# Sample-head attention scores computed from float32r high/low splits of q and k, with new split buffers and a smaller DMA scratch area

A Trainium2 kernel in raw Bass, reviewed for correctness before it was run.

## The reference

~~~python
import math
import jax, jax.numpy as jnp
from jax import lax
import numpy as np
D_MODEL = 1024
BATCH = 1
SEQ = 128
DEPTH = 2
DEC_BATCH = 1
DEC_SEQ = 512
PAST_LEN = 128
GRID_W = 64
D_MIX = D_MODEL
D_ATTN = D_MIX // 2
D_CONV = D_MIX - D_ATTN
N_HEADS = 4
HEAD_DIM = D_ATTN // (2 * N_HEADS)
V_DIM = 2 * HEAD_DIM
CONV_W = 3
D_FF = 2816
ROPE_BASE = 10000.0
EPS = 1e-6
Q_BLOCK = 128
N_MOD = 6
D_IN = 3 * D_ATTN + 3 * D_CONV
SPLITS = (D_ATTN, 2 * D_ATTN, 3 * D_ATTN, 3 * D_ATTN + D_CONV, 3 * D_ATTN + 2 * D_CONV)
kernel_name = 'hybrid_diffattn_shortconv_dit_step'
def _rmsnorm(x, g):
    xf = x.astype(jnp.float32)
    r = lax.rsqrt(jnp.mean(xf * xf, axis=-1, keepdims=True) + EPS)
    return (xf * r).astype(x.dtype) * g
def _dwconv3(u, w):
    up = jnp.pad(u, ((0, 0), (1, 1), (0, 0)))
    return up[:, :-2] * w[0] + up[:, 1:-1] * w[1] + up[:, 2:] * w[2]
def _grid_angles(n_tok):
    rows = n_tok // GRID_W
    row = jnp.repeat(jnp.arange(rows, dtype=jnp.float32), GRID_W)
    col = jnp.tile(jnp.arange(GRID_W, dtype=jnp.float32), rows)
    n_freq = HEAD_DIM // 4
    inv = ROPE_BASE ** (-jnp.arange(n_freq, dtype=jnp.float32) / n_freq)
    return row[:, None] * inv[None], col[:, None] * inv[None]
def _rot_axis(x, ang):
    half = x.shape[-1] // 2
    cos = jnp.cos(ang)[None, :, None, None, :].astype(x.dtype)
    sin = jnp.sin(ang)[None, :, None, None, :].astype(x.dtype)
    x1, x2 = x[..., :half], x[..., half:]
    return jnp.concatenate([x1 * cos - x2 * sin, x2 * cos + x1 * sin], axis=-1)
def _rope_2d(x, ang_row, ang_col):
    h = HEAD_DIM // 2
    return jnp.concatenate([_rot_axis(x[..., :h], ang_row), _rot_axis(x[..., h:], ang_col)], axis=-1)
def _diff_attention(q, k, v, lam):
    bsz, lq = q.shape[:2]
    nb = lq // Q_BLOCK
    qb = q.reshape(bsz, nb, Q_BLOCK, N_HEADS, 2, HEAD_DIM).transpose(1, 0, 2, 3, 4, 5)
    scale = HEAD_DIM ** -0.5
    def block(qblk):
        s = jnp.einsum('bqhsd,bkhsd->bhsqk', qblk, k).astype(jnp.float32) * scale
        p = jax.nn.softmax(s, axis=-1)
        a = p[:, :, 0] - lam * p[:, :, 1]
        return jnp.einsum('bhqk,bkhe->bqhe', a.astype(v.dtype), v)
    o = lax.map(block, qb)
    return o.transpose(1, 0, 2, 3, 4).reshape(bsz, lq, N_HEADS, V_DIM)
def setup_inputs(seed: int = 0) -> dict:
    key = jax.random.key(seed)
    ks = jax.random.split(key, 24)
    f32 = jnp.float32
    nrm = lambda k, shape, s: jax.random.normal(k, shape, f32) * s
    return {
        'x_prompt': nrm(ks[0], (BATCH, SEQ, D_MODEL), 1.0),
        'x_sample': nrm(ks[1], (DEC_BATCH, DEC_SEQ, D_MODEL), 1.0),
        'cache_k': nrm(ks[2], (DEC_BATCH, DEPTH, PAST_LEN, N_HEADS, 2, HEAD_DIM), 1.0),
        'cache_v': nrm(ks[3], (DEC_BATCH, DEPTH, PAST_LEN, N_HEADS, V_DIM), 1.0),
        'c': nrm(ks[4], (DEC_BATCH, D_MODEL), 1.0),
        'c_ctx': nrm(ks[5], (D_MODEL,), 1.0),
        'w_mod': nrm(ks[6], (DEPTH, D_MODEL, N_MOD * D_MODEL), D_MODEL ** -0.5),
        'b_mod': nrm(ks[7], (DEPTH, N_MOD * D_MODEL), 0.02),
        'norm1_g': 1.0 + nrm(ks[8], (DEPTH, D_MODEL), 0.02),
        'w_in': nrm(ks[9], (DEPTH, D_MODEL, D_IN), D_MODEL ** -0.5),
        'q_norm_g': 1.0 + nrm(ks[10], (DEPTH, HEAD_DIM), 0.02),
        'k_norm_g': 1.0 + nrm(ks[11], (DEPTH, HEAD_DIM), 0.02),
        'lambda_q1': nrm(ks[12], (DEPTH, HEAD_DIM), 0.1),
        'lambda_k1': nrm(ks[13], (DEPTH, HEAD_DIM), 0.1),
        'lambda_q2': nrm(ks[14], (DEPTH, HEAD_DIM), 0.1),
        'lambda_k2': nrm(ks[15], (DEPTH, HEAD_DIM), 0.1),
        'subln_g': 1.0 + nrm(ks[16], (DEPTH, V_DIM), 0.02),
        'conv_w': nrm(ks[17], (DEPTH, CONV_W, D_CONV), CONV_W ** -0.5),
        'conv_norm_g': 1.0 + nrm(ks[18], (DEPTH, D_CONV), 0.02),
        'w_out': nrm(ks[19], (DEPTH, D_MIX, D_MODEL), D_MIX ** -0.5),
        'norm2_g': 1.0 + nrm(ks[20], (DEPTH, D_MODEL), 0.02),
        'w_up': nrm(ks[21], (DEPTH, D_MODEL, 2 * D_FF), D_MODEL ** -0.5),
        'ffn_conv_w': nrm(ks[22], (DEPTH, CONV_W, 2 * D_FF), CONV_W ** -0.5),
        'w_down': nrm(ks[23], (DEPTH, D_FF, D_MODEL), D_FF ** -0.5),
    }
def reference(x_prompt, x_sample, cache_k, cache_v, c, c_ctx, w_mod, b_mod, norm1_g, w_in,
              q_norm_g, k_norm_g, lambda_q1, lambda_k1, lambda_q2, lambda_k2, subln_g,
              conv_w, conv_norm_g, w_out, norm2_g, w_up, ffn_conv_w, w_down):
    def layer(l, x, cvec, ctx_kv, ang):
        m = (jax.nn.silu(cvec) @ w_mod[l] + b_mod[l])[..., None, :]
        sh1, sc1, g1, sh2, sc2, g2 = jnp.split(m, N_MOD, axis=-1)
        h = _rmsnorm(x, norm1_g[l]) * (1 + sc1) + sh1
        bsz, n = x.shape[:2]
        q, k, v, bg, cg, xc = jnp.split(h @ w_in[l], SPLITS, axis=-1)
        q = _rmsnorm(q.reshape(bsz, n, N_HEADS, 2, HEAD_DIM), q_norm_g[l])
        k = _rmsnorm(k.reshape(bsz, n, N_HEADS, 2, HEAD_DIM), k_norm_g[l])
        v = v.reshape(bsz, n, N_HEADS, V_DIM)
        if ang is None:
            k_all, v_all = k, v
        else:
            q = _rope_2d(q, *ang)
            k = _rope_2d(k, *ang)
            k_all = jnp.concatenate([ctx_kv[0], k], axis=1)
            v_all = jnp.concatenate([ctx_kv[1], v], axis=1)
        lam_init = 0.8 - 0.6 * math.exp(-0.3 * l)
        f = lambda a: a.astype(jnp.float32)
        lam = (jnp.exp(jnp.sum(f(lambda_q1[l]) * f(lambda_k1[l])))
               - jnp.exp(jnp.sum(f(lambda_q2[l]) * f(lambda_k2[l]))) + lam_init)
        o = _diff_attention(q, k_all, v_all, lam)
        o = (_rmsnorm(o, subln_g[l]) * (1.0 - lam_init)).reshape(bsz, n, D_ATTN)
        y = _rmsnorm(bg * _dwconv3(cg * xc, conv_w[l]), conv_norm_g[l])
        x = x + g1 * (jnp.concatenate([o, y], axis=-1) @ w_out[l])
        h2 = _rmsnorm(x, norm2_g[l]) * (1 + sc2) + sh2
        a, b = jnp.split(_dwconv3(h2 @ w_up[l], ffn_conv_w[l]), 2, axis=-1)
        x = x + g2 * ((jax.nn.silu(a) * b) @ w_down[l])
        return x, k, v
    xp = x_prompt
    ks_new, vs_new = [], []
    for l in range(DEPTH):
        xp, k_l, v_l = layer(l, xp, c_ctx, None, None)
        ks_new.append(k_l)
        vs_new.append(v_l)
    y_prompt = xp
    new_k = jnp.stack(ks_new, axis=1)
    new_v = jnp.stack(vs_new, axis=1)
    ang = _grid_angles(x_sample.shape[1])
    xs = x_sample
    for l in range(DEPTH):
        xs, _, _ = layer(l, xs, c, (cache_k[:, l], cache_v[:, l]), ang)
    y_sample = xs
    return (y_prompt, y_sample, new_k, new_v)
_drawn_inputs = setup_inputs
def setup_inputs(seed=0):
    import zlib
    import numpy as np
    out = dict(_drawn_inputs(seed))
    spreads = {}
    factors = {'norm1_g': 2.932,
     'q_norm_g': 8.0,
     'lambda_q1': 3.171,
     'lambda_q2': 4.166,
     'lambda_k2': 5.615,
     'subln_g': 6.35,
     'conv_norm_g': 5.401,
     'norm2_g': 3.163}
    for name, (base, spread) in spreads.items():
        noise = np.random.default_rng([zlib.crc32(name.encode()), seed]).standard_normal(out[name].shape)
        drawn = base * np.exp(spread * noise) if base else spread * noise
        out[name] = __import__('jax').numpy.asarray(drawn.astype(out[name].dtype))
    for name, factor in factors.items():
        out[name] = (out[name] * factor).astype(out[name].dtype)
    return out
~~~

## The kernel before

This version passed the check below.

Parts that the change does not touch are left out, as marked.

~~~python
import math
from contextlib import ExitStack
import concourse.bass as bass
import numpy as np
from concourse import mybir
F32 = mybir.dt.float32
F32R = mybir.dt.float32r
ALU = mybir.AluOpType
ACT = mybir.ActivationFunctionType
AX = mybir.AxisListType
ds = bass.ds
P = 128
D = 1024
KT = D // P
DEPTH = 2
SEQ, DEC, PAST = 128, 512, 128
NH, HD, VD = 4, 64, 128
D_ATTN = D_CONV = 512
FF = 2816
NMOD = 6
GRID_W = 64
EPS = 1e-6
SCALE = HD ** -0.5
T = 644
HALF = T // 2
C_PROMPT, C_SAMPLE = 1, 130
TOK_TILES = [C_PROMPT] + [C_SAMPLE + P * i for i in range(DEC // P)]
NT = len(TOK_TILES)
PIECES = [(C_PROMPT, SEQ, 0, C_PROMPT, 0), (C_SAMPLE, HALF - C_SAMPLE, 0, C_SAMPLE, 1),
          (HALF, C_SAMPLE + DEC - HALF, 1, 0, 1)]
TILE_CUTS = [(t, max(c0, h * HALF) - c0, min(c0 + P, (h + 1) * HALF) - max(c0, h * HALF), h, max(c0 - h * HALF, 0))
             for t, c0 in enumerate(TOK_TILES) for h in range(2) if max(c0, h * HALF) < min(c0 + P, (h + 1) * HALF)]
B_RMS = [(5, 6), (5, 6), (3, 4)]
B_SUM, C_SUM = 6, 400
N_KEY = PAST + DEC
TILE_SEQ = [0] + [1] * (DEC // P)
K_PROMPT, K_PAST, K_SAMPLE = 0, SEQ, SEQ + PAST
UC = 256
SLOT = KT * UC
QC, KH = 512, KT // 2
C_U, O_U, G_U = 6, 12, 16
N_SPLIT = 18
SPLIT_SLOT = N_SPLIT // 2
N_GATE = FF // P
CLASSIC = [0, 6]
N_CLASSIC = len(CLASSIC)
CHUNKS = [6, 6, 5, 5]
CH0 = [0, 6, 12, 17]
S_LAYER = N_GATE - N_CLASSIC
FIRST = 1
HELD = CLASSIC[1]
BLK = KH * P
DW = 2 * P
MOD_PRE = 8
MOD_LAYER = 24
RAW_SLOT = N_SPLIT // 2
RAW_PRE = 0
MOD_PRE_G, MOD_LAYER_G = MOD_PRE // 2, MOD_LAYER // 2
NORM1, MIXN = 2 * KT, 2 * 4
NORMED = NORM1 + MIXN
LAG = 3
QUAD = 32
LAST = DEPTH - 1
POOL_FULL = 2
GAP_A = [10] * LAST + [6]
# ... lines 66 to 78 left out
ORDER = [load_order(l) for l in range(DEPTH)]
# ... lines 80 to 88 left out
BANKS = [(0, 1, 2), (3, 4, 5)]
B_GATE = [[(0, 1), (5, 6)], [(2, 3), (4, 7)]]
# ... lines 91 to 105 left out
S_GATES = [g for g in range(N_GATE) if g not in CLASSIC]
# ... lines 107 to 120 left out
V_FT = 2 * FF // P
V_N = V_FFN + 3 * V_FT
ROUNDS = NH * NT
HALVES = 24
N_SMALL = 8
N_ROWS = 10
YT_BANKS = [6, 7, 0, 1, 3, 4, 2, 5, 6, 7]
YT_EARLY = 3
YT_WAITS = {0: 4, 2: 6, 4: 7, NT: KT}
OT_BANKS = [2, 3, 4, 0, 1]
MOD_BANK = 7
PRE_SLOT = {0: 0, 4: 2, 1: 1, 5: 3, 2: 4, 6: 5, 3: 6, 7: 7}
# ... lines 133 to 136 left out
LAM_INIT = [0.8 - 0.6 * math.exp(-0.3 * i) for i in range(DEPTH)]
def hybrid_step(nc, x_prompt, x_sample, cache_k, cache_v, c_sample, c_ctx, w_mod, b_mod, norm1_g, w_in, q_norm_g,
# ... lines 139 to 141 left out
    with ctx:
        def sb(name, shape, dt=F32, scope=None):
            return (scope or ctx).enter_context(nc.sbuf_tensor(name, shape, dt))
        def sem(name):
            return ctx.enter_context(nc.semaphore(name))
# ... lines 147 to 185 left out
        mix = ExitStack()
        h_hi = sb("h_hi", [P, KT, T], F32R, scope=mix)
        h_lo = sb("h_lo", [P, KT, T], F32R, scope=mix)
        first = ExitStack()
        mod_q = sb("mod_q", [P, 4, SLOT], scope=first)
        first.close()
        aT = sb("aT", [P, N_KEY], scope=mix)
        rope_q = sb("rope_q", [P, 2, 2, 4, HD], scope=mix)
        qT = sb("qT", [P, NH, NT * P], scope=mix)
        kT = sb("kT", [P, NH, K_SAMPLE + DEC], scope=mix)
        v = sb("v", [P, 6, D_ATTN], scope=mix)
        pair = ExitStack()
        mod_p = sb("mod_p", [P, 2, SLOT], scope=pair)
        pair.close()
        cgb = sb("cgb", [P, 2, T], scope=mix)
        tap = tmp
        y = sb("y", [P, 4, T], scope=mix)
        sb("pair_rest", [P, 2 * SLOT - 6 * T], scope=mix)
        norm = ExitStack()
        hn = sb("hn", [P, 4, T], scope=norm)
        norm.close()
        prep = ExitStack()
        qraw = sb("qraw", [P, 2, D_ATTN], scope=prep)
        qn = sb("qn", [P, NT, D_ATTN], scope=prep)
        rt = sb("rt", [P, 2, D_ATTN], scope=prep)
        kc = sb("kc", [P, D_ATTN], scope=prep)
        prep.close()
        stage = ExitStack()
        xin = sb("xin", [P, NT, D], scope=stage)
        stage.close()
        att = ExitStack()
        probs = sb("probs", [P, 2, 2, N_KEY], scope=att)
        o = sb("o", [P, ROUNDS, VD], scope=att)
        att.close()
        mix.close()
        last_out = ExitStack()
        yo = sb("yo", [P, NT, D], scope=last_out)
# ... lines 223 to 247 left out
        ps = ctx.enter_context(nc.psum_tensor("ps", [P, 8, 512], F32))
# ... lines 249 to 255 left out
        whi_f, wlo_f = (t[:, :, :].rearrange("p b n -> p (b n)") for t in (w_hi, w_lo))
        whi_b, wlo_b = (t.rearrange("p (b n) -> p b n", n=BLK) for t in (whi_f, wlo_f))
        hb_hi, hb_lo = (t[:, :, :, :].rearrange("p k s n -> p k (s n)") for t in (hc_hi, hc_lo))
        hfv = hfull[:, :, :].rearrange("p k (h n) -> p k h n", h=2)
        mf = modv[:, :, :, :].rearrange("p v t s -> p (v t s)")
        raw_full = [sem("raw_full0"), sem("raw_full1")]
        pre_full = [sem("pre_full%d" % u) for u in range(MOD_PRE)]
        hi_done = [sem("hi_done0"), sem("hi_done1")]
        split_full = [sem("split_full0"), sem("split_full1")]
        unit_done = [sem("unit_done0"), sem("unit_done1")]
        mod_used = sem("mod_used")
        row_read, modT_full, mod_ready = sem("row_read"), sem("modT_full"), sem("mod_ready")
        c_in, small_in, rows_in, rope_full, xp_in, kv_in, out_done = (
            sem(s) for s in ("c_in", "small_in", "rows_in", "rope_full", "xp_in", "kv_in", "out_done"))
        part_in = [sem("part_in0"), sem("part_in1")]
        part_hi, part_lo = sem("part_hi"), sem("part_lo")
        id_in, rows_copied, halves_ready = sem("id_in"), sem("rows_copied"), sem("halves_ready")
        xs_in = [sem("xs_in0"), sem("xs_in1")]
        bank3_first = sem("bank3_first")
        sq_added, y_out = sem("sq_added"), sem("y_out")
        const_ready, silu_c, setup_full, setup_read = (sem("const_ready"), sem("silu_c"), sem("setup_full"),
                                                       sem("setup_read"))
        lam_ready, lam_exp, cT_ready = sem("lam_ready"), sem("lam_exp"), sem("cT_ready")
        xT_full, xT_read = sem("xT_full"), sem("xT_read")
        x_ready, sq_ready, ssq_ready = sem("x_ready"), sem("sq_ready"), sem("ssq_ready")
        stat_full, rms_ready = sem("stat_full"), sem("rms_ready")
        sum_ready = sem("sum_ready")
        diag_ready, rb_full = sem("diag_ready"), sem("rb_full")
        tmp_ready, hh_ready, h_ready = sem("tmp_ready"), sem("hh_ready"), sem("h_ready")
        qkv_full, qkv_read, qsq_ready, qsum_ready, qrms_ready, qk_ready, qkT_full, qkT_read, v_ready = (
            sem(s) for s in ("qkv_full", "qkv_read", "qsq_ready", "qsum_ready", "qrms_ready", "qk_ready",
                             "qkT_full", "qkT_read", "v_ready"))
        nk_out = sem("nk_out")
        conv_full, cg_read, xb_read = sem("conv_full"), sem("cg_read"), sem("xb_read")
        qk_full, max_ready, exp_done, a_ready, aT_full, aT_ready, pv_full, o_read = (
            sem(s) for s in ("qk_full", "max_ready", "exp_done", "a_ready", "aT_full", "aT_ready", "pv_full",
                             "o_read"))
# ... lines 293 to 330 left out
        def _(sp):
# ... lines 332 to 367 left out
            for l in range(DEPTH):
# ... lines 369 to 389 left out
                def mod_pair(h):
                    if h == 6:
                        sp.wait_ge(o_read, ROUNDS * (l + 1))
                    elif h == 7:
                        sp.wait_ge(mix_ready, MIXN * (l + 1))
# ... lines 395 to 402 left out
                def gap_first():
                    sp.wait_ge(o_read, ROUNDS * (l + 1))
                    if l < LAST:
                        free_of_mod(2 * 9)
# ... lines 407 to 485 left out
                def down_block(c, q):
# ... lines 487 to 497 left out
                    sp.dma_start(raw[:, q % 2, 0:CHUNKS[c] * DW].rearrange("p (t n) -> p t n", n=DW),
                                 w_down_v[:, k0:k0 + CHUNKS[c], q * DW:(q + 1) * DW]).then_inc(dn_full[q % 2], 16)
                for c in range(len(CHUNKS)):
                    for g in s_gates(c):
# ... lines 502 to 587 left out
        def _(pe):
# ... lines 589 to 667 left out
            def pre_sum(h):
                for u in range(2):
                    mod_sum(None, h, u, None)
            def x_sample(ks):
                for k in ks:
                    bank = (2 + k) % 5
# ... lines 674 to 707 left out
            mm(ps[:, 1, 0:256], ones[0:1, :], brow[0:1, 512:768], start=True, stop=True)
            mm(ps[:, 0, :], ones[0:1, :], brow[0:1, 0:512], start=True, stop=True).then_inc(setup_full, 1)
            pe.wait_ge(cT_ready, 1)
            for u in range(2):
# ... lines 712 to 716 left out
            for l in range(DEPTH):
# ... lines 718 to 804 left out
                for p in range(1, 3):
                    pe.wait_ge(split_full[0], l * SPLIT_SLOT + 2 + p)
                    for t in range(NT):
# ... lines 808 to 811 left out
                        if t:
                            pe.wait_ge(qkT_read, 11 * l + NT * (p - 1) + t)
                        elif p > 1:
                            pe.wait_ge(qkT_read, 11 * l + NT * (p - 1) + 1)
                        for s in range(4):
                            ins = nc.tensor.transpose(ps[:, 6 - t % 2, s * P:(s + 1) * P],
# ... lines 818 to 826 left out
                    if i % 4 == 0:
                        pe.wait_ge(split_full[b], usable(l, n))
                    if i >= 2:
                        j = i - 2
                        if (j // 4) % 3 == 0:
                            pe.wait_ge(cg_read, 8 * l + (4 * (j // 12) + j % 4 + 1))
                        else:
                            pe.wait_ge(xb_read, 16 * l + (8 * (j // 12) + (j % 12) - 4 + 1))
                    ins = gemm(ps[:, h, 0:HALF], b, KT, UC, tile * P,
                               lambda k: h_hi[:, k, h * HALF:(h + 1) * HALF],
                               lambda k: h_lo[:, k, h * HALF:(h + 1) * HALF])
                    ins.then_inc(unit_done[b] if i % 4 == 3 else conv_full, 1)
                def qk_scores(i):
                    hd, t = divmod(i, NT)
                    if i:
                        pe.wait_ge(exp_done, ROUNDS * l + i)
                    else:
                        pe.wait_ge(qkT_read, 11 * l + 11)
                    for s in range(2):
                        if t == 0:
                            parts, k0 = [(0, SEQ)], K_PROMPT
                        else:
                            parts, k0 = ([(512, N_KEY), (0, 512)], [(384, N_KEY), (0, 384)])[s], K_PAST
                        for j, (a, e) in enumerate(parts):
                            if s and j:
                                pe.wait_ge(bank3_first, (ROUNDS - NH) * l + (hd * (NT - 1) + t))
                            ins = mm(scores[:, s * N_KEY + a:s * N_KEY + e],
                                     qT[s * HD:(s + 1) * HD, hd, t * P:(t + 1) * P],
                                     kT[s * HD:(s + 1) * HD, hd, k0 + a:k0 + e], start=True, stop=True)
                            if s == 0 and j == 0 and t:
                                ins.then_inc(bank3_first, 1)
                    ins.then_inc(qk_full, 1)
                def key_tiles(i):
                    return [0] if i % NT == 0 else [1, 2, 3, 4, 5]
                def transposes(i):
                    pe.wait_ge(a_ready, ROUNDS * l + (i + 1))
                    if i:
                        pe.wait_ge(aT_ready, ROUNDS * l + i)
                    for j in range(len(key_tiles(i))):
                        ins = nc.tensor.transpose(probsT[:, j * P:(j + 1) * P], probs[:, i % 2, 0, j * P:(j + 1) * P],
                                                  ident[:, :])
                    ins.then_inc(aT_full, 1)
                def pv(i):
                    pe.wait_ge(aT_ready, ROUNDS * l + (i + 1))
                    if i:
                        pe.wait_ge(o_read, ROUNDS * l + i)
                    else:
                        pe.wait_ge(mod_ready, MOD_LAYER_G * l + (MOD_PRE_G + 6))
                    tiles, hd = key_tiles(i), i // NT
# ... lines 876 to 900 left out
                def out_unit(n, b):
                    def chain(j, h, k0=0, k1=KT):
                        wh, wl = (half[:, b, :].rearrange("p (t n) -> p t n", n=UC)[:, :, j * P:(j + 1) * P]
                                  for half in (w_hi, w_lo))
# ... lines 905 to 926 left out
                    else:
                        for j in range(2):
# ... lines 929 to 938 left out
                            if l < LAST:
                                if n == 1 and j == 0:
                                    mod_turn(l, 6)
                                elif n == 1:
                                    pair_sum(7)
                pe.wait_ge(o_read, ROUNDS * l + ROUNDS)
                for n in range(4):
                    pe.wait_ge(split_full[n % 2], usable(l, O_U + n))
# ... lines 947 to 991 left out
                def up_gate(g):
# ... lines 993 to 1028 left out
                    product(6, T4, bx, False)
                def down(c, m, k0, k1):
                    kf, b = CHUNKS[c], m // 2 % 2
                    wh, wl = (half[:, b, 0:kf * DW].rearrange("p (t n) -> p t n", n=DW)[
# ... lines 1033 to 1075 left out
        def _(act):
            A = nc.scalar.activation
            def rows(l, h):
# ... lines 1079 to 1082 left out
                else:
                    act.wait_ge(mod_used, MOD_LAYER * l + (MOD_PRE + 2 * h + 2))
                    if l and h == 1:
                        act.wait_ge(modT_full, MOD_LAYER_G * l + (MOD_PRE_G + 1))
                A(mod_row[:, :], ps[:, sum_bank(l, h), :], ACT.Copy).then_inc(row_read, 1)
            act.wait_ge(const_ready, 1)
            act.dma_start(crow[0:KT, :], c_ctx.rearrange("(t n) -> t n", n=P)).then_inc(c_in, 16)
# ... lines 1090 to 1119 left out
            def split_hi_of(l, n, i=None, size=SLOT):
# ... lines 1121 to 1123 left out
                if l and n < 2:
                    act.wait_ge(dn_done, dm(l - 1, len(CHUNKS) - 1, 5 + 2 * n) + 1)
                A(w_hi[:, b, 0:size], raw[:, b, 0:size], ACT.Copy).then_inc(hi_done[b], 1)
            def second_part_hi():
                act.wait_ge(part_in[1], 16)
                A(w_hi[:, 0, 2 * QC:4 * QC], raw[:, 0, 2 * QC:4 * QC], ACT.Copy).then_inc(hi_done[0], 1)
            act.wait_ge(setup_full, 3)
            A(vecs[:, 1, :], ps[:, 6, 0:V_N], ACT.Copy)
            act.wait_ge(setup_full, 4)
            A(qkg[:, :, :, :].rearrange("p a l n -> p (a l n)"), ps[:, 1, 0:256], ACT.Copy)
            A(lamb[:, :, :, :].rearrange("p a l n -> p (a l n)"), ps[:, 0, :], ACT.Copy).then_inc(rows_copied, 1)
            rows(None, 0)
            for j in range(2):
                act.wait_ge(part_in[0], 16)
                A(w_hi[:, 0, j * QC:(j + 1) * QC], raw[:, 0, j * QC:(j + 1) * QC], ACT.Copy).then_inc(part_hi, 1)
            for l in range(DEPTH):
                def split_hi(n, i=None, size=SLOT):
# ... lines 1141 to 1171 left out
                def qk_copy(n):
# ... lines 1173 to 1181 left out
                    act.wait_ge(qkT_full, 11 * l + (n + 1))
                    A(dst, ps[:, bank, :].rearrange("p (s n) -> p s n", n=P), ACT.Copy).then_inc(qkT_read, 1)
                def item(p, t):
                    if t < NT - 1:
# ... lines 1186 to 1190 left out
                    if n >= 2:
                        act.wait_ge(qk_ready, 2 * NT * l + (n - 1))
                    A(qraw[:, n % 2, :], ps[:, t, :], ACT.Copy).then_inc(qkv_read, 1)
                    if l == 0 and n == NT - 1:
                        for j in range(1, 3):
# ... lines 1196 to 1201 left out
                for p in range(3):
# ... lines 1203 to 1208 left out
                        split_hi(2 * p + 2)
                    for t in range(2 if p == 0 else 0, NT):
                        if t == NT - 1 and p:
                            rows(l, 2 * p + 1)
                        if t == 2 and p == 0 and l == 0:
                            rows(l, 1)
                        if t == NT - 1 and p == 0:
                            qk_copy(0)
                        if t == NT - 1:
                            split_hi(2 * p + 3)
                        if p < 2:
                            item(p, t)
                            continue
                        if t < NT - 1:
                            act.wait_ge(qkv_full, 12 * l + (4 * p + t + 1))
                        else:
                            act.wait_ge(unit_done[1], done(l, 2 * p + 1))
                        A(v[:, t + (t > 0), :], ps[:, t, :], ACT.Copy).then_inc(v_ready, 1)
                for i in range(HALVES):
                    unit, tile, h = i // 4, (i % 4) // 2, i % 2
                    if unit % 3 == 0:
                        if i == 12:
                            act.wait_ge(xb_read, 16 * l + 8)
                        if i % 4 == 3:
                            act.wait_ge(unit_done[unit % 2], done(l, C_U + unit))
                        else:
                            act.wait_ge(conv_full, 18 * l + (3 * unit + i % 4 + 1))
                        A(cgb[:, tile, h * HALF:(h + 1) * HALF], ps[:, h, 0:HALF], ACT.Copy).then_inc(cg_read, 1)
                    if 1 <= i < ROUNDS + 1:
                        w = P if (i - 1) % NT == 0 else N_KEY
                        act.wait_ge(aT_full, ROUNDS * l + i)
                        A(aT[:, 0:w], probsT[:, 0:w], ACT.Copy).then_inc(aT_ready, 1)
                    if i < ROUNDS:
                        w = P if i % NT == 0 else N_KEY
                        if i == 0:
                            act.wait_ge(nk_out, 16 * l + 16)
                            act.wait_ge(out_done, 16 * l + 16)
                        act.wait_ge(max_ready, ROUNDS * l + (i + 1))
                        for s in range(2):
                            ins = A(probs[:, i % 2, s, 0:w], scores[:, s * N_KEY:s * N_KEY + w], ACT.Exp,
# ... lines 1249 to 1251 left out
                    if 2 <= i < ROUNDS + 2:
                        r = i - 2
                        act.wait_ge(pv_full, ROUNDS * l + (r + 1))
                        A(o[:, r, :], ps[:, 7, 0:VD], ACT.Copy)
                        A(junk[:, :], ps[:, 7, 0:VD], ACT.Square, accum_out=ssq_o[:, r:r + 1]
# ... lines 1257 to 1300 left out
                def h_high(k):
# ... lines 1302 to 1304 left out
                    base = k // KH * T
                    A(hb_hi[:, k % KH, base:base + T], hfull[:, k, :], ACT.Copy).then_inc(hh2_ready, 1)
                for k in range(KT):
                    h_full(k)
# ... lines 1309 to 1312 left out
                def combo_hi(part, kh, h, order):
                    act.wait_ge(tsum_ready, 4 * l + order)
                    A(t_part(part, 0), hfv[:, KH * kh:KH * (kh + 1), h, :], ACT.Copy).then_inc(thi_ready, 1)
                def gate_copy(j):
                    act.wait_ge(unit_done[j], done(l, G_U + j))
# ... lines 1318 to 1333 left out
                def centre(g, s):
# ... lines 1335 to 1342 left out
                    u = ub_held if g == HELD else ub
                    A(cen[:, s, :], u[:, s, :], ACT.Copy, scale=vecs[:, l, w:w + 1]).then_inc(cen_ready, 1)
                def silu(g):
                    act.wait_ge(taps_ready, 2 * (N_GATE * l + g) + 1)
                    A(cen[:, 0, :], cen[:, 0, :], ACT.Silu).then_inc(silu_ready, 1)
                def gate_hi(g):
# ... lines 1349 to 1352 left out
                    if g == FIRST + 1:
                        act.wait_ge(t_ready, 4 * l + 4)
                    A(gg[:, g - CH0[c], 0, :], gt[:, :], ACT.Copy).then_inc(gh_ready, 1)
                def up_split_hi(g, i):
                    n, c = su(l, g), chunk_of(g)
# ... lines 1358 to 1363 left out
                    if i == 3:
                        b = a22_block(g)
                        act.wait_ge(blk_full[b], loaded(l, g, b))
                        A(whi_f[:, 6 * BLK:7 * BLK], raw_f[:, b * BLK:(b + 1) * BLK], ACT.Copy).then_inc(up_hi[3], 1)
                        return
                    src = raw_b[:, 2 * i:2 * (i + 1), :]
# ... lines 1370 to 1376 left out
                    else:
                        act.wait_ge(sum_full[4], summed(l, g))
                        act.wait_ge(sum5_ready, su(l, g) + 1)
                    A(whi_b[:, 2 * i:2 * (i + 1), :], src, ACT.Copy).then_inc(up_hi[i], 1)
                def down_split_hi(c, q):
                    n = su(l, s_gates(c)[-1])
# ... lines 1383 to 1387 left out
                    w = CHUNKS[c] * DW
                    A(w_hi[:, q % 2, 0:w], raw[:, q % 2, 0:w], ACT.Copy).then_inc(dn_hi[q % 2], 1)
                def snapshot(g, dst, bank, product, read, ready):
                    n = su(l, g)
                    act.wait_ge(prod_done, 7 * n + product)
                    act.wait_ge(read, n)
                    A(dst[:, :], ps[:, bank, 0:HALF], ACT.Copy).then_inc(ready, 1)
                combo_hi(T1, 0, 0, 1)
                up_split_hi(FIRST, 0)
# ... lines 1397 to 1467 left out
        def _(dve):
            V = nc.vector
# ... lines 1470 to 1513 left out
            for k in range(KT):
                dve.wait_ge(xT_full, k + 3)
                V.tensor_copy(x[:, k, C_SAMPLE:C_SAMPLE + DEC], ps[:, (2 + k) % 5, :]).then_inc(xT_read, 1)
                if k == 2:
                    dve.wait_ge(setup_full, 1)
# ... lines 1519 to 1539 left out
            def split_lo_of(l, n, i=None, size=SLOT):
                b = n % 2
                dve.wait_ge(hi_done[b], at(l * SPLIT_SLOT + (n // 2 + 1), i))
                V.tensor_tensor(w_lo[:, b, 0:size], raw[:, b, 0:size], w_hi[:, b, 0:size].bitcast(F32),
                                ALU.subtract).then_inc(split_full[b], 1)
            dve.wait_ge(rows_copied, 1)
            for l in range(DEPTH):
# ... lines 1547 to 1554 left out
            def first_part_lo(j):
                dve.wait_ge(part_hi, j + 1)
                V.tensor_tensor(w_lo[:, 0, j * QC:(j + 1) * QC], raw[:, 0, j * QC:(j + 1) * QC],
                                w_hi[:, 0, j * QC:(j + 1) * QC].bitcast(F32), ALU.subtract).then_inc(part_lo, 1)
            first_part_lo(0)
            first_post(0)
            for l in range(DEPTH):
                def split_lo(n, i=None, size=SLOT):
                    split_lo_of(l, n, i, size)
                def gains(vec, gain_col, k0=0, k1=KT):
                    V.scalar_tensor_tensor(out=gain[:, k0:k1, :], in0=modv[:, vec + 1, k0:k1, :], scalar=1.0,
                                           in1=vecs[:, l, gain_col + k0:gain_col + k1].unsqueeze(2).broadcast_to(
# ... lines 1567 to 1569 left out
                def second_part_lo():
                    dve.wait_ge(hi_done[0], 1)
                    part = slice(2 * QC, 4 * QC)
                    V.tensor_tensor(w_lo[:, 0, part], raw[:, 0, part], w_hi[:, 0, part].bitcast(F32), ALU.subtract
                                    ).then_inc(split_full[0], 1)
                def norm_pair(k0):
                    def scaled(i, pieces):
                        for c0, n, h, p0, s in pieces:
# ... lines 1578 to 1600 left out
                    dve.drain()
                def norm_tiles(k0, k1):
                    dve.wait_ge(rb_full, 3 * NT * l + NT)
                    for i in range(k0, k1 + 1):
# ... lines 1605 to 1613 left out
                        if i >= k0 + 1:
                            k = i - 1
                            for s, (c0, n) in enumerate(((C_PROMPT, SEQ), (C_SAMPLE, DEC))):
                                dve.wait_ge(hh_ready, NORMED * l + 2 * k + s + 1)
                                V.scalar_tensor_tensor(
                                    out=h_lo[:, k, c0:c0 + n], in0=hn[:, k % 4, c0:c0 + n],
                                    scalar=modv[:, 0, k, s:s + 1], in1=h_hi[:, k, c0:c0 + n].bitcast(F32),
                                    op0=ALU.add, op1=ALU.subtract).then_inc(h_ready, 1)
                    dve.drain()
                def rope_tables():
# ... lines 1624 to 1701 left out
                        if t == 0:
                            V.tensor_tensor(groups(qn[:, 0, :]), groups(q),
                                            qkg[:, p, l, :].unsqueeze(1).broadcast_to([P, 8, HD]), ALU.mult
                                            ).then_inc(qk_ready, 1)
                            continue
                        V.tensor_tensor(groups(rt[:, 0, :]), groups(q),
                                        rope_q[:, p, 0, t - 1, :].unsqueeze(1).broadcast_to([P, 8, HD]), ALU.mult)
                        for m in range(2):
                            def member(ap, m):
                                return ap.rearrange("p (a m n) -> p a m n", m=2, n=16)[:, :, m, :]
                            sn = member(rope_q[:, p, 1, t - 1, :], m).unsqueeze(1).broadcast_to([P, 8, 2, 16])
                            V.tensor_tensor(member(rt[:, 1, :], m).rearrange("p (g a) n -> p g a n", a=2),
                                            member(q, 1 - m).rearrange("p (g a) n -> p g a n", a=2), sn, ALU.mult)
                        dve.drain()
                        V.tensor_tensor(qn[:, t, :], rt[:, 0, :], rt[:, 1, :], ALU.add).then_inc(qk_ready, 1)
                    if p == 2:
                        split_lo(7)
                mod_post(l, 5)
                for i in range(HALVES):
                    unit, tile, h = i // 4, (i % 4) // 2, i % 2
                    pair, kind = divmod(unit, 3)
                    if 1 <= i < ROUNDS + 1:
                        r = (i - 1) % 2
                        w = P if (i - 1) % NT == 0 else N_KEY
                        dve.wait_ge(exp_done, ROUNDS * l + i)
                        V.reciprocal(rec[:, r, :], sums[:, r, :])
                        dve.drain()
                        V.tensor_tensor(rec[:, r, 1:2], rec[:, r, 1:2], neglam[:, l:l + 1], ALU.mult)
                        V.tensor_scalar(probs[:, r, 0, 0:w], probs[:, r, 0, 0:w], rec[:, r, 0:1], None, ALU.mult)
                        dve.drain()
                        V.scalar_tensor_tensor(out=probs[:, r, 0, 0:w], in0=probs[:, r, 1, 0:w],
                                               scalar=rec[:, r, 1:2], in1=probs[:, r, 0, 0:w], op0=ALU.mult,
                                               op1=ALU.add).then_inc(a_ready, 1)
                    if i == ROUNDS + 2:
                        dve.wait_ge(orms_ready, l + 1)
                        V.reciprocal(ssq_o[:, :], ssq_o[:, :])
                        dve.drain()
# ... lines 1739 to 1745 left out
                            dve.wait_ge(conv_full, 18 * l + (3 * unit + i % 4 + 1))
                        cols = slice(h * HALF, (h + 1) * HALF)
                    z = cgb[:, tile, :]
                    if kind == 1:
                        dve.wait_ge(cg_read, 8 * l + (4 * pair + i % 4 + 1))
                        V.tensor_tensor(z[:, cols], ps[:, h, 0:HALF], z[:, cols], ALU.mult).then_inc(xb_read, 1)
                    elif kind == 2:
                        k = 2 * pair + tile
                        V.tensor_tensor(y[:, k, cols], ps[:, h, 0:HALF], tap[:, tile, cols], ALU.mult
                                        ).then_inc(xb_read, 1)
                    if i < ROUNDS:
                        w = P if i % NT == 0 else N_KEY
                        dve.wait_ge(qk_full, ROUNDS * l + (i + 1))
                        V.reduce_max(mx[:, i % 2, :],
                                     scores[:, 0:2 * N_KEY].rearrange("p (s n) -> p s n", s=2)[:, :, 0:w], AX.X)
                        dve.drain()
                        V.tensor_scalar(nbias[:, i % 2, :], mx[:, i % 2, :], -SCALE, None, ALU.mult
                                        ).then_inc(max_ready, 1)
                    if unit and i % 4 == (2 if kind == 1 else 1):
                        split_lo(C_U + unit + 1)
                    if kind == 1 and h:
                        def cw(j):
                            w = V_CONV + 4 * j + 2 * pair + tile
                            return vecs[:, l, w:w + 1]
                        dve.drain()
                        V.tensor_scalar(tap[:, tile, :], z, cw(1), None, ALU.mult)
                        for j, off in ((0, 0), (2, 2)):
                            dve.drain()
                            V.scalar_tensor_tensor(out=tap[:, tile, 1:T - 1], in0=z[:, off:off + T - 2],
                                                   scalar=cw(j), in1=tap[:, tile, 1:T - 1], op0=ALU.mult, op1=ALU.add)
                        dve.drain()
                    elif kind == 2 and h:
                        dve.drain()
                        if k == 0:
                            V.tensor_tensor(ssq[:, :], y[:, k, :], y[:, k, :], ALU.mult)
                        else:
                            ins = V.tensor_tensor(sq[:, :], y[:, k, :], y[:, k, :], ALU.mult)
# ... lines 1783 to 1788 left out
                for t in range(NT):
                    c0 = TOK_TILES[t]
                    dve.wait_ge(oT_hi, NT * l + (t + 1))
                    V.scalar_tensor_tensor(out=h_lo[:, 0:4, c0:c0 + P],
                                           in0=ps[:, OT_BANKS[t], :].rearrange("p (s n) -> p s n", n=P),
                                           scalar=vecs[:, l, V_SUB:V_SUB + 1],
                                           in1=h_hi[:, 0:4, c0:c0 + P].bitcast(F32),
                                           op0=ALU.mult, op1=ALU.subtract).then_inc(oT_read, 1)
                    if t == 2:
                        reciprocals(1)
# ... lines 1799 to 1898 left out
                def gate_lo(g):
                    c = chunk_of(g)
                    dve.wait_ge(gh_ready, N_GATE * l + g + 1)
                    V.tensor_tensor(gg[:, g - CH0[c], 1, :], gt[:, :], gg[:, g - CH0[c], 0, :].bitcast(F32),
                                    ALU.subtract).then_inc(g_ready, 1)
                def up_split_lo(g, i):
                    dve.wait_ge(up_hi[i], su(l, g) + 1)
# ... lines 1906 to 1911 left out
                    V.tensor_tensor(wlo_b[:, pair, :], raw_b[:, pair, :] if i else first_pair(g),
                                    whi_b[:, pair, :].bitcast(F32), ALU.subtract).then_inc(up_lo[i], 1)
                def down_split_lo(c, q):
                    dve.wait_ge(dn_hi[q % 2], dq(l, c, q) + 1)
                    w = CHUNKS[c] * DW
                    V.tensor_tensor(w_lo[:, q % 2, 0:w], raw[:, q % 2, 0:w], w_hi[:, q % 2, 0:w].bitcast(F32),
                                    ALU.subtract).then_inc(dn_lo[q % 2], 1)
                def c11(g):
                    n = su(l, g)
# ... lines 1921 to 1937 left out
                def down_add(c, m):
                    dve.wait_ge(dn_done, dm(l, c, m) + 1)
                    add_to_x(down_banks(c, m), 5, m, None, x_ready if c == len(CHUNKS) - 1 else dn_read)
                V.tensor_tensor(h11, h11, h12, ALU.subtract).then_inc(tsum_ready, 1)
                V.tensor_tensor(h12, h22, h12, ALU.subtract).then_inc(tsum_ready, 1)
                dve.drain()
                V.scalar_tensor_tensor(out=h22, in0=h11, scalar=-1.0, in1=h22, op0=ALU.mult, op1=ALU.subtract
# ... lines 1945 to 2031 left out
def _tables():
    half = HD // 2
    nf = HD // 4
    inv = (10000.0 ** (-np.arange(nf, dtype=np.float32) / nf)).astype(np.float32)
    tok = np.arange(DEC)
    ang = np.concatenate([np.tile(pos.astype(np.float32)[:, None] * inv[None], (1, 2))
                          for pos in (tok // GRID_W, tok % GRID_W)], axis=1)
    sign = np.tile(np.repeat(np.float32([-1, 1]), nf), 2)
    both = np.stack([np.cos(ang), np.sin(ang) * sign]).astype(np.float32)
    assert both.shape == (2, DEC, 2 * half)
    return {"ident": np.eye(P, dtype=np.float32),
            "rope": np.ascontiguousarray(both.reshape(2, DEC // P, P, HD).transpose(2, 0, 1, 3))}
_INS = ['x_prompt', 'x_sample', 'cache_k', 'cache_v', 'c', 'c_ctx', 'w_mod', 'b_mod', 'norm1_g', 'w_in', 'q_norm_g',
        'k_norm_g', 'lambda_q1', 'lambda_k1', 'lambda_q2', 'lambda_k2', 'subln_g', 'conv_w', 'conv_norm_g', 'w_out',
        'norm2_g', 'w_up', 'ffn_conv_w', 'w_down']
_OUTS = [(1, SEQ, D), (1, DEC, D), (1, DEPTH, SEQ, NH, 2, HD), (1, DEPTH, SEQ, NH, VD)]
def kernel(**inputs):
    import concourse.bacc as _bacc
    from concourse.bass_utils import run_bass_kernel_spmd as _run
    nc = _bacc.Bacc("TRN2", target_bir_lowering=False, num_devices=1)
    tables = _tables()
    arrays, args = {}, []
    for name in _INS + ["ident", "rope"]:
        a = np.ascontiguousarray(inputs[name] if name in inputs else tables[name])
        arrays[f"in_{name}_dram"] = a
        args.append(nc.dram_tensor(f"in_{name}_dram", a.shape, mybir.dt.from_np(a.dtype), kind="ExternalInput").ap())
    for i, shape in enumerate(_OUTS):
        args.append(nc.dram_tensor(f"out_{i}_dram", shape, F32, kind="ExternalOutput").ap())
    hybrid_step(nc, *args)
    r = _run(nc, [arrays], core_ids=[0])
    return tuple(r.results[0][f"out_{i}_dram"] for i in range(len(_OUTS)))
~~~

## The change

The score matmuls for the sample tokens previously ran in plain float32. They now use the same high/low float32r scheme as the projections: ACT rounds one head's q and k to a high part, DVE subtracts to get the low part, and PE accumulates hi·hi, hi·lo and lo·hi in PSUM. The split is done once per head, while PE works on that head's prompt tile, which still reads `qT` and `kT` in float32. Four new buffers hold the parts, and the DMA scratch area shrinks to make room for them.

~~~diff
--- before.py
+++ after.py
@@ -200,8 +200,10 @@
         cgb = sb("cgb", [P, 2, T], scope=mix)
         tap = tmp
         y = sb("y", [P, 4, T], scope=mix)
         sb("pair_rest", [P, 2 * SLOT - 6 * T], scope=mix)
+        qs = [sb("qs_hi", [P, DEC], F32R, scope=mix), sb("qs_lo", [P, DEC], F32R, scope=mix)]
+        ks = [sb("ks_hi", [P, N_KEY], F32R, scope=mix), sb("ks_lo", [P, N_KEY], F32R, scope=mix)]
         norm = ExitStack()
         hn = sb("hn", [P, 4, T], scope=norm)
         norm.close()
         prep = ExitStack()
@@ -270,9 +272,9 @@
         part_in = [sem("part_in0"), sem("part_in1")]
         part_hi, part_lo = sem("part_hi"), sem("part_lo")
         id_in, rows_copied, halves_ready = sem("id_in"), sem("rows_copied"), sem("halves_ready")
         xs_in = [sem("xs_in0"), sem("xs_in1")]
-        bank3_first = sem("bank3_first")
+        bank3_first, head_hi, head_lo = sem("bank3_first"), sem("head_hi"), sem("head_lo")
         sq_added, y_out = sem("sq_added"), sem("y_out")
         const_ready, silu_c, setup_full, setup_read = (sem("const_ready"), sem("silu_c"), sem("setup_full"),
                                                        sem("setup_read"))
         lam_ready, lam_exp, cT_ready = sem("lam_ready"), sem("lam_exp"), sem("cT_ready")
@@ -841,21 +843,27 @@
                     if i:
                         pe.wait_ge(exp_done, ROUNDS * l + i)
                     else:
                         pe.wait_ge(qkT_read, 11 * l + 11)
-                    for s in range(2):
-                        if t == 0:
-                            parts, k0 = [(0, SEQ)], K_PROMPT
-                        else:
-                            parts, k0 = ([(512, N_KEY), (0, 512)], [(384, N_KEY), (0, 384)])[s], K_PAST
-                        for j, (a, e) in enumerate(parts):
-                            if s and j:
-                                pe.wait_ge(bank3_first, (ROUNDS - NH) * l + (hd * (NT - 1) + t))
-                            ins = mm(scores[:, s * N_KEY + a:s * N_KEY + e],
-                                     qT[s * HD:(s + 1) * HD, hd, t * P:(t + 1) * P],
-                                     kT[s * HD:(s + 1) * HD, hd, k0 + a:k0 + e], start=True, stop=True)
-                            if s == 0 and j == 0 and t:
-                                ins.then_inc(bank3_first, 1)
+                    if t == 0:
+                        for s in range(2):
+                            ins = mm(scores[:, s * N_KEY:s * N_KEY + SEQ],
+                                     qT[s * HD:(s + 1) * HD, hd, 0:P],
+                                     kT[s * HD:(s + 1) * HD, hd, K_PROMPT:K_PROMPT + SEQ], start=True, stop=True)
+                        ins.then_inc(qk_full, 1)
+                        return
+                    if t == 1:
+                        pe.wait_ge(head_lo, NH * l + hd + 1)
+                    for j, parts in enumerate((((512, N_KEY), (384, N_KEY)), ((0, 512), (0, 384)))):
+                        for n, (ql, kl) in enumerate(((0, 0), (0, 1), (1, 0))):
+                            for s, (a, e) in enumerate(parts):
+                                if s and j and n == 0:
+                                    pe.wait_ge(bank3_first, (ROUNDS - NH) * l + (hd * (NT - 1) + t))
+                                ins = mm(scores[:, s * N_KEY + a:s * N_KEY + e],
+                                         qs[ql][s * HD:(s + 1) * HD, (t - 1) * P:t * P],
+                                         ks[kl][s * HD:(s + 1) * HD, a:e], start=n == 0, stop=n == 2)
+                                if s == 0 and j == 0 and n == 2:
+                                    ins.then_inc(bank3_first, 1)
                     ins.then_inc(qk_full, 1)
                 def key_tiles(i):
                     return [0] if i % NT == 0 else [1, 2, 3, 4, 5]
                 def transposes(i):
@@ -1223,10 +1231,19 @@
                             act.wait_ge(qkv_full, 12 * l + (4 * p + t + 1))
                         else:
                             act.wait_ge(unit_done[1], done(l, 2 * p + 1))
                         A(v[:, t + (t > 0), :], ps[:, t, :], ACT.Copy).then_inc(v_ready, 1)
+                def head_split_hi(hd):
+                    act.wait_ge(qkT_read, 11 * l + 11)
+                    if hd:
+                        act.wait_ge(qk_full, ROUNDS * l + NT * hd)
+                    act.wait_ge(head_lo, NH * l + hd)
+                    A(qs[0][:, :], qT[:, hd, P:NT * P], ACT.Copy)
+                    A(ks[0][:, :], kT[:, hd, K_PAST:K_PAST + N_KEY], ACT.Copy).then_inc(head_hi, 1)
                 for i in range(HALVES):
                     unit, tile, h = i // 4, (i % 4) // 2, i % 2
+                    if i < ROUNDS and i % NT == 0:
+                        head_split_hi(i // NT)
                     if unit % 3 == 0:
                         if i == 12:
                             act.wait_ge(xb_read, 16 * l + 8)
                         if i % 4 == 3:
@@ -1716,8 +1733,13 @@
                         V.tensor_tensor(qn[:, t, :], rt[:, 0, :], rt[:, 1, :], ALU.add).then_inc(qk_ready, 1)
                     if p == 2:
                         split_lo(7)
                 mod_post(l, 5)
+                def head_split_lo(hd):
+                    dve.wait_ge(head_hi, NH * l + hd + 1)
+                    V.tensor_tensor(qs[1][:, :], qT[:, hd, P:NT * P], qs[0][:, :].bitcast(F32), ALU.subtract)
+                    V.tensor_tensor(ks[1][:, :], kT[:, hd, K_PAST:K_PAST + N_KEY], ks[0][:, :].bitcast(F32),
+                                    ALU.subtract).then_inc(head_lo, 1)
                 for i in range(HALVES):
                     unit, tile, h = i // 4, (i % 4) // 2, i % 2
                     pair, kind = divmod(unit, 3)
                     if 1 <= i < ROUNDS + 1:
@@ -1760,8 +1782,10 @@
                                      scores[:, 0:2 * N_KEY].rearrange("p (s n) -> p s n", s=2)[:, :, 0:w], AX.X)
                         dve.drain()
                         V.tensor_scalar(nbias[:, i % 2, :], mx[:, i % 2, :], -SCALE, None, ALU.mult
                                         ).then_inc(max_ready, 1)
+                    if i < ROUNDS and i % NT == 0:
+                        head_split_lo(i // NT)
                     if unit and i % 4 == (2 if kind == 1 else 1):
                         split_lo(C_U + unit + 1)
                     if kind == 1 and h:
                         def cw(j):
@@ -2047,9 +2071,10 @@
 _OUTS = [(1, SEQ, D), (1, DEC, D), (1, DEPTH, SEQ, NH, 2, HD), (1, DEPTH, SEQ, NH, VD)]
 def kernel(**inputs):
     import concourse.bacc as _bacc
     from concourse.bass_utils import run_bass_kernel_spmd as _run
-    nc = _bacc.Bacc("TRN2", target_bir_lowering=False, num_devices=1)
+    nc = _bacc.Bacc("TRN2", target_bir_lowering=False, num_devices=1,
+                     dynamic_dma_scratch_size=2048)
     tables = _tables()
     arrays, args = {}, []
     for name in _INS + ["ident", "rope"]:
         a = np.ascontiguousarray(inputs[name] if name in inputs else tables[name])
~~~

## The check

The check is the build for the chip, then a run in the instruction-level simulator with its race detector on. The run must end, and the outputs must be finite and agree with the reference within bounds. The ways it can end:

A. it passes
B. a data race: two accesses to the same memory (SBUF, PSUM or DRAM) that nothing orders, a PSUM bank conflict among them
C. a semaphore race: a wait that different increments can meet, or an increment or clear that is not ordered with a wait and can change what the wait sees
D. deadlock or hang: instructions wait on each other for ever, whether the build finds the cycle, the simulator stops, or the run times out
E. NaN or inf turns up in an output or on the way
F. wrong values: finite, but they differ from the reference by more than the check allows
G. a read of memory that was never written or still holds another tile's data, or an access out of bounds
H. the build refuses the kernel: no space, an operand or instruction that the hardware rules do not allow, or a check of the builder such as low-precision accumulation
I. the chip stops the program with an error

## The review, before the run

**PSUM banks and accumulation groups.** The matmuls use 1280 columns of `scores`.
- `s=0` writes (512,640) into bank 3 and (0,512) into bank 2. `s=1` writes (384,640), columns 1024–1279, into bank 4, and (0,384), columns 640–1023, into bank 3.
- The interleaved pairs are therefore banks 3 and 4 for `j=0`, then 2 and 3 for `j=1`. No two open groups share a bank.
- Bank 3 passes from row group 0 to row group 1. The Trainium skill's PSUM page says different row tiles may not access one bank at the same time.
- `bank3_first` now increments at `n == 2`, the last write of the first group, and the wait sits before `s=1, j=1, n=0`.
- Its count is four increments per head and 16 per layer, against `(ROUNDS - NH) * l + (hd * (NT - 1) + t)`. This is exact.
- The second `start=True` in bank 3 clears bits, not data, and the first group no longer accumulates.

**`qk_full` on the last `s=1` matmul.** Its 384 columns follow a 512-column matmul of the other row group, so a shorter tile ends the round. This is safe only if matmuls complete in program order. The TensorE page of the Trainium skill states that they do. The old code also signalled only from `s=1`.

**Split buffers, WAR.**
- ACT overwrites `qs[0]` and `ks[0]` after `act.wait_ge(qk_full, ROUNDS * l + NT * hd)`, when every round of earlier heads is done.
- It also waits `head_lo >= NH * l + hd`, so DVE has finished reading the old high part.
- DVE's low-part writes follow `head_hi`, so they inherit the PE ordering.
- For `hd=0` of layer 1, the chain from `qk_full` through `max_ready` to ACT covers layer 0.

**Split buffers, RAW.**
- ACT waits `qkT_read >= 11*l+11` before reading its own copies.
- DVE waits `head_hi >= NH*l+hd+1`, and PE waits `head_lo >= NH*l+hd+1` at `t == 1`.
- Each semaphore has one incrementing engine and four increments per layer.
- The increment sits on the second of two in-order operations, as in the existing `o`/`junk` pair.

**Deadlock.**
- At i=0, PE's prompt round needs no split. DVE finishes the max, then `head_split_lo(0)`, whose `head_hi` came from ACT at the top of i=0. PE's round 1 then proceeds.
- At i=5, 10 and 15, ACT's wait for `qk_full` of 5, 10 or 15 was already met, because the previous `exp` needed it.
- `head_lo` of 1, 2 or 3 was issued five DVE iterations earlier.
- `max_ready` is raised before the DVE split, so `exp` is not blocked.

**Indices and initialisation.** `qT[:, hd, P:NT*P]` is 512 columns, and PE indexes it by `(t-1)*P`. `kT[:, hd, 128:768]` is 640 columns, so `a:e` needs no base. Both buffers are fully written before use.

**Numerics.** Only lo·lo is dropped, as with a product of two split operands. The rounding pattern, an ACT write to F32R and then a DVE subtract through `.bitcast(F32)`, matches `w_hi`/`w_lo`.

**Space and aliasing.**
- The buffers add (512+640)·2·4 = 9216 bytes per partition. The scratch change frees 16384−2048 = 14336, against the 16 KiB default carveout on the skill's SBUF page.
- They come after `pair_rest`, so `mod_p` still covers exactly `cgb`, `y` and the pad.
- `hn`, `qraw`/`qn`/`rt`/`kc`, `xin` and `probs`/`o` all shift together, so their overlap with each other is unchanged.
- Overlap with the FFN-phase tensors does change. `qs`/`ks` die before `o_read` completes, so SP loads gated on `o_read` are safe over them.
- `o` and `kc` move up and could meet an FFN tensor they did not meet before. That part is not visible.

**Build rules.** All float32r widths (128, 256, 384, 512) are even. K=64 at start partition 64 matches on both operands. A Pool-queue DMA in the omitted code would have only 2 KiB of scratch.

**Least trusted place:** the shifted scopes together with the scratch reduction. Next is the completion order of the two row groups at the end of `qk_scores`.

A 77%, B 9%, C 1%, D 2%, E 1%, F 2%, G 2%, H 5%, I 1%

Forecast: A

## The result

The version passed the check.

## An earlier try

An earlier version of this change failed with a data race:

~~~text
RaceCondition: Single-core race (core 0)
WRITE(rope_q) without proper synchronization with prior op READ(mod_q) which is PE instruction #258, but this WRITE is only synchronized with PE instructions through #254.
Prior Instruction I-1782 :  PE Matmult out=[dt.float32@ps_set+397056:[[4096, 32], [1, 256]]] in=[dt.float32@mod_q_set+2816:[[8192, 128], [1, 256]], dt.float32@cT_set+96:[[256, 128], [1, 32]]] start_tensor_calc=True stop_tensor_calc=False tile_size=(128, 32) tile_position=(0, 96) 
Current Instruction I-15647 : DVE TensorTensor wait:S[rope_full]>=16 out=[dt.float32@rope_q_set:[[1024, 128], [1, 256]]] in=[dt.float32@rope_set:[[512, 128], [1, 256]], dt.float32@qkg_set:[[256, 128], [0, 4], [1, 64]]] op=AluOpType.mult 
~~~

From that version to this one:

~~~diff
--- before.py
+++ after.py
@@ -184,31 +184,31 @@
         xsq = sb("xsq", [P, NT, D], scope=early)
         early.close()
         mix = ExitStack()
         h_hi = sb("h_hi", [P, KT, T], F32R, scope=mix)
         h_lo = sb("h_lo", [P, KT, T], F32R, scope=mix)
         first = ExitStack()
         mod_q = sb("mod_q", [P, 4, SLOT], scope=first)
         first.close()
         aT = sb("aT", [P, N_KEY], scope=mix)
-        qs = [sb("qs_hi", [P, DEC], F32R, scope=mix), sb("qs_lo", [P, DEC], F32R, scope=mix)]
-        ks = [sb("ks_hi", [P, N_KEY], F32R, scope=mix), sb("ks_lo", [P, N_KEY], F32R, scope=mix)]
         rope_q = sb("rope_q", [P, 2, 2, 4, HD], scope=mix)
         qT = sb("qT", [P, NH, NT * P], scope=mix)
         kT = sb("kT", [P, NH, K_SAMPLE + DEC], scope=mix)
         v = sb("v", [P, 6, D_ATTN], scope=mix)
         pair = ExitStack()
         mod_p = sb("mod_p", [P, 2, SLOT], scope=pair)
         pair.close()
         cgb = sb("cgb", [P, 2, T], scope=mix)
         tap = tmp
         y = sb("y", [P, 4, T], scope=mix)
         sb("pair_rest", [P, 2 * SLOT - 6 * T], scope=mix)
+        qs = [sb("qs_hi", [P, DEC], F32R, scope=mix), sb("qs_lo", [P, DEC], F32R, scope=mix)]
+        ks = [sb("ks_hi", [P, N_KEY], F32R, scope=mix), sb("ks_lo", [P, N_KEY], F32R, scope=mix)]
         norm = ExitStack()
         hn = sb("hn", [P, 4, T], scope=norm)
         norm.close()
         prep = ExitStack()
         qraw = sb("qraw", [P, 2, D_ATTN], scope=prep)
         qn = sb("qn", [P, NT, D_ATTN], scope=prep)
         rt = sb("rt", [P, 2, D_ATTN], scope=prep)
         kc = sb("kc", [P, D_ATTN], scope=prep)
         prep.close()
~~~

## Which parts matter

Each of these was run through the same check:

- the change without its part at lines 845 to 857 (from `for s in range(2):`) of the kernel before: passed the check
- the change without its part at lines 1227 to 1229 (from `for i in range(HALVES):`) of the kernel before: deadlocked ("DeadlockException: Deadlock detected! / simulate(): machine quiescent with 56 timeline(s) still parked — deadlock: /   core 0 I-119: parked on SemWait { wait: SyncWait { sync_type: semaphore, id: 112, ant_name: Some("split_full0"), wait_mode: sem_ge_imm, wait_value: Some(6), wait_reg: None }, receive_overhead_ns: 0 }")

## Why

**Placement of `qs` and `ks`.** This decides the outcome, because an earlier try differed only here.

- `mod_q` has 4 · 2048 = 8192 columns. It is closed at once, so the tensors after it start at its first column.
- `aT` takes columns 0–639 and `rope_q` 640–1663. `rope_q` therefore lies wholly in slot 0 of `mod_q` (columns 0–2047).
- The earlier try put the four new buffers (512·2 + 640·2 = 2304 columns) between `aT` and `rope_q`. `rope_q` then began at 2944, in slot 1.
- The message fits exactly. The matmul read `mod_q_set+2816` for 256 columns, 2816–3071, and the DVE write covered the first 256 columns of `rope_q`, 2944–3199. They share 2944–3071.
- That write was ordered only through PE instruction #254, and the read was #258. The ordering reached far enough for the old address but not for the new one.

In this version the buffers come after `sb("pair_rest", [P, 2 * SLOT - 6 * T], scope=mix)`. `rope_q`, `qT`, `kT`, `v`, `cgb` and `y` keep their old offsets. `mod_p` spans 10368–14463, and `qs` starts at 14464, past `mod_q` and `mod_p` alike. Of the scopes shown, only those opened after the new buffers and before `mix.close()`, such as `prep`, `stage` and `att`, move up by 2304 columns. The pass shows no reported conflict there.

**The split handshake.**
- ACT writes the high parts and raises `head_hi` once per head.
- DVE waits `dve.wait_ge(head_hi, NH * l + hd + 1)`, writes the low parts and raises `head_lo`.
- PE waits `pe.wait_ge(head_lo, NH * l + hd + 1)` at `t == 1`. Each semaphore has four increments per layer, which matches `NH * l`.
- Reuse between the heads of one layer is held by `act.wait_ge(qk_full, ROUNDS * l + NT * hd)` for PE's reads and `act.wait_ge(head_lo, NH * l + hd)` for DVE's.

The run without the ACT part deadlocked. In DVE's code, `head_split_lo(0)` stands at trip i=0. The first `split_lo(C_U + unit + 1)` of that loop comes later, at i=6. With no `head_hi`, DVE stops at i=0 and never reaches the later `split_full` increments. The printed wait, `split_full0` ≥ 6, fits a downstream waiter. Its engine is not named in the message.

**No cycle in the full version.** PE's prompt round needs no split. DVE raises `max_ready` before `head_split_lo`, so ACT's `exp` for a head's prompt round does not wait on DVE's half of that head's split.

**Shared PSUM bank.** `scores` splits at columns 512 and 1024, so the middle bank takes (512, 640) from `s=0` and then 640–1023 from `s=1`. The increment moved to `n == 2`, the last product of the first group. It fires four times per head against `(ROUNDS - NH) * l + (hd * (NT - 1) + t)`, which gives 1 to 16 per layer. Left at `n == 0`, it would no longer have shown that the first group's later products had finished before the second group starts in that bank (not run).

**Numbers.** The change without its part in `qk_scores` also passed, still scoring in float32 while the split buffers were filled. Both arithmetics therefore meet the bounds, and dropping lo·lo costs less than the check allows.

**Not settled.** The wait that covers slot 0 of `mod_q` is in lines left out. Whether the smaller DMA scratch was needed is not run, and neither is the speed gain.

## On a chip

The pass does not show that 2 KiB of DMA scratch suffices on a chip: the Trainium skill's page on debugging hangs names too many descriptors for the carveout on the Pool queue as a cause of hangs, and the code shown does not settle which DMAs use that queue. Nothing shown compares the simulator's float32r rounding, on which the high/low split rests, with the chip's.

## The review in hindsight

The forecast was right. The deciding step was "They come after `pair_rest`, so `mod_p` still covers exactly `cgb`, `y` and the pad", together with naming the shifted scopes as the least trusted place. The earlier try failed on exactly this kind of fault, a tensor moved relative to an older overlay.

There is one real gap. Of the two overlays `mod_q` and `mod_p`, the review tested the placement against `mod_p` only. The overlay that broke in the earlier try was `mod_q`, which is closed before `aT` and lies under `aT`, `rope_q`, `qT`, `kT` and part of `v`. Adding up the declared sizes (640, 1024, 2560, 3072) would have shown that `rope_q` sits inside slot 0 and that every one of these tensors keeps its offset. That would have closed the `mod_q` overlay from code in plain view.

The handshake counts and the order of DVE's work at i=0 were worked out correctly. The deadlock of the run without ACT's part fits the dependence of DVE and PE on `head_hi`, though the printed wait is on another semaphore.

## What to carry to other kernels

When a new buffer is added to a stack of overlaid allocations, write out the column ranges before and after, and check the new buffer and every tensor that moves against every scope, earlier or later, that shares its columns. A semaphore that protects one slot of the old tenant need not protect the next slot, so a shift alone can turn ordered code into a race. Place the buffer after the last overlay whose ordering depends on addresses, and recheck whatever still shifts.
